# A change to a kernel

A Trainium2 kernel in raw Bass. Each change is traced through the code before it is run; then its result is given, and at the end why.

## The inputs

From the reference program:

~~~python
D_MODEL = 1024
BATCH = 1
SEQ = 512
DEPTH = 2
GRID_W = 64
CTX_LEN = 256
EPS = 1e-6
LRU_WIDTH = D_MODEL // 2
LRU_BLOCKS = 8
LRU_BLOCK_W = LRU_WIDTH // LRU_BLOCKS
LRU_C = 8.0
CONV_W = 4
CONV_LEFT = 2
ATT_HEADS = 4
ATT_DH = 64
ATT_DV = 2 * ATT_DH
ATT_QK_W = ATT_HEADS * 2 * ATT_DH
ATT_WIDTH = ATT_HEADS * ATT_DV
Q_BLOCK = 128
ROPE_BASE = 10000.0
EVEN_IN = 2 * LRU_WIDTH + 2 * ATT_QK_W + ATT_WIDTH
EVEN_MIX = LRU_WIDTH + ATT_WIDTH
S5_GROUP = 16
S5_GROUPS = D_MODEL // S5_GROUP
S5_STATE = 64
S5_CHUNK = 128
N_EXPERTS = 64
TOP_K = 6
D_EXPERT = 256
ROUTED_SCALE = 2.5
MOE_BLOCK = 128
kernel_name = 'hybrid_rglru_diffattn_s5_moe_prefix_dit'
~~~

The reference program's inputs, by name, type and shape:

~~~text
x: float32 [1, 512, 1024]
c: float32 [1, 1024]
ctx: float32 [1, 256, 1024]
c_ctx: float32 [1024]
mod_w: float32 [2, 1024, 6144]
mod_b: float32 [2, 6144]
norm1_g: float32 [2, 1024]
norm2_g: float32 [2, 1024]
ar_w_in: float32 [1, 1024, 2560]
ar_w_out: float32 [1, 1024, 1024]
lru_conv_w: float32 [1, 4, 512]
lru_conv_b: float32 [1, 512]
lru_lam: float32 [1, 2, 512]
lru_r_w: float32 [1, 2, 8, 64, 64]
lru_r_b: float32 [1, 2, 512]
lru_i_w: float32 [1, 2, 8, 64, 64]
lru_i_b: float32 [1, 2, 512]
attn_q_g: float32 [1, 64]
attn_k_g: float32 [1, 64]
attn_lam_q1: float32 [1, 64]
attn_lam_k1: float32 [1, 64]
attn_lam_q2: float32 [1, 64]
attn_lam_k2: float32 [1, 64]
attn_subln_g: float32 [1, 128]
s5_a_re: float32 [1, 2, 64, 64]
s5_a_im: float32 [1, 2, 64, 64]
s5_log_step: float32 [1, 2, 64, 64]
s5_b_re: float32 [1, 2, 64, 64, 16]
s5_b_im: float32 [1, 2, 64, 64, 16]
s5_c_re: float32 [1, 2, 64, 16, 64]
s5_c_im: float32 [1, 2, 64, 16, 64]
s5_d: float32 [1, 1024]
s5_glu_w: float32 [1, 1024, 2048]
s5_glu_b: float32 [1, 2048]
router_w: float32 [2, 1024, 64]
router_bias: float32 [2, 64]
exp_w_gate: float32 [2, 64, 1024, 256]
exp_w_up: float32 [2, 64, 1024, 256]
exp_w_down: float32 [2, 64, 256, 1024]
sh_w_gate: float32 [2, 1024, 256]
sh_w_up: float32 [2, 1024, 256]
sh_w_down: float32 [2, 256, 1024]
~~~

## The kernel

This version passes the check below. Parts that the changes do not touch are left out, as marked.

~~~python
import math
from contextlib import ExitStack
import numpy as np
import concourse.bass as bass
from concourse import mybir
F32, BF16, I32, U32 = mybir.dt.float32, mybir.dt.bfloat16, mybir.dt.int32, mybir.dt.uint32
ALU = mybir.AluOpType
ACT = mybir.ActivationFunctionType
AX = mybir.AxisListType
P = 128
D = 1024
KD = D // P
# ... lines 13 to 16 left out
LAM_INIT = 0.8 - 0.6 * math.exp(-0.3 * 0)
# ... lines 18 to 27 left out
    def wait(self):
        self.eng.wait_ge(self.sem, self.n)
# ... lines 30 to 36 left out
    both = np.stack([np.stack([cos, cos], axis=2), np.stack([-sin, sin], axis=2)], axis=1)
    return np.ascontiguousarray(both.reshape(512, 2, 64).astype(np.float32))
LAT, CTX = 512, 256
NTOK = LAT + CTX
NL, NT0 = LAT // P, NTOK // P
LRU, LF = 512, 4
DH, DV, NH = 64, 128, 4
XLAT, XCTX = 0, LAT + 3
XPAD = LAT + CTX + 6
def mixer0(nc, io, st):
    x = st['x']
    ctx = ExitStack()
    with nc.cleanup_on_exit(), ctx:
        def sb(name, shape, dt=F32):
            return ctx.enter_context(nc.sbuf_tensor(f"{name}_a", shape, dt))
        def sem(name):
            return nc.alloc_semaphore(f"{name}_a")
        hT = sb("hT", [P, KD, NTOK])
        qT, kT = hT[:, 0:NH, :], hT[:, NH:2 * NH, :]
        W = sb("W", [P, 2, KD, 512])
        w_out = W[:].rearrange("p a k (two n) -> p (a k two n)", two=1).rearrange("p (k n) -> p k n", n=D)
        QK = sb("QK", [P, NT0, D])
        o = QK[:, 0:3, :].rearrange("p t d -> p (t d)").rearrange("p (t h d) -> p t h d", h=NH, d=DV)
        ybT = QK[:, 3:6, :].rearrange("p t d -> p (t d)").rearrange("p (h n) -> p h n", n=NTOK)
        V = sb("V", [P, NT0, NH * DV])
        xa = sb("xa", [P, 2, XPAD])
        xc = sb("xc", [P, LF, XPAD])
        gate = sb("gate", [P, LF, NTOK])
        hs = sb("hs", [P, LF, NTOK])
        RIAT = sb("RIAT", [P, 4, 2, NTOK])
        R, I, A, T = (RIAT[:, j] for j in range(4))
        flatR = RIAT[:].rearrange("p a b n -> p (a b) n")
        prob = [[flatR[:, 2 * b + m, :] for m in range(2)] for b in range(2)]
        probT = [flatR[:, 4 + b, :] for b in range(2)]
        sqt = RIAT[:, 3].rearrange("p b n -> p (b n)")
        ident = sb("ident", [P, P])
        g1 = xc[:].rearrange("p f n -> p (f n)")[:, 0:2 * D].rearrange("p (s d) -> p s d", s=2)
        modc = sb("modc", [P, 2, 2, KD])
        gcol = sb("gcol", [P, KD])
        ss = sb("ss", [P, NT0])
        pv = sb("pv", [11, LRU])
        pcol = sb("pcol", [P, LF, 11])
        decay = sb("decay", [P, LF, 2])
        sp1 = sb("sp1", [P, LF, 2])
        sp2 = sb("sp2", [P, LF, 2])
        bd = sb("bd", [P, 2, 2, LF, P])
        rope = sb("rope", [P, NL, 2, DH])
        gqk = sb("gqk", [P, 2, DH])
        ropeg = sb("ropeg", [P, 2, 2, NL, DH])
        lamv = sb("lamv", [P, 4, DH])
        lams = sb("lams", [P, 4])
        qss = sb("qss", [P, NT0, 16])
# ... lines 89 to 95 stand in the diff
        def bank(b, n=512, at=0):
            return ps[:, b * 512 + at:b * 512 + at + n]
        x_in = [sem(f"x_in{t}") for t in range(NT0)]
        small_in, tables_in, rows_in, bd_zero, bd_in, g1_in, wout_in = (sem(n) for n in
                                                             ("small_in", "tables_in", "rows_in", "bd_zero", "bd_in", "g1_in", "wout_in"))
        w_in = [sem(f"w_in{b}") for b in range(2)]
        names = ("ident_done sq_done var_done sd_done hn_done hT_mm hT_act hT_dve pcol_mm pcol_done pads_done xa_mm "
                 "xa_done conv_done gate_mm gate_done lru_mm sig_done at_done b2_done sqrt_done tm_mm tm_done lru_done "
                 "qss_done qsd_done rope_done qkT_mm qkT_act qkT_dve s_mm max_done exp_done p_done pT_mm pT_done "
                 "o_mm o_done oss_done osd_done on_done oT_mm oT_done y_mm y_used decay_e decay_l decay_done "
                 "lam_sum lam_exp chain achain")
        S = {n: sem(n) for n in names.split()}
        block = ctx.enter_context(nc.Block())
        CHUNKS = [LRU, 0, 2 * LRU, 2 * LRU + 512, 2 * LRU + 1024]
        ROUNDS = [(0, 0), (0, 1), (1, 0), (1, 1)]
# ... lines 111 to 116 stand in the diff
                src = io['x'][0, t * P:(t + 1) * P, :] if t < NL else io['ctx'][0, (t - NL) * P:(t - NL + 1) * P, :]
                sp.dma_start(x[:, t, :], src).then_inc(x_in[t], 16)
            for s in range(2):
                sp.dma_start(modc[:, s], io['modrow'][0, s, 0:2 * D].rearrange("(j p k) -> p j k", j=2, k=KD)).then_inc(small_in, 16)
# ... lines 121 to 127 left out
            for c, col in enumerate(CHUNKS):
                if c >= 2:
                    sp.wait_ge(*((S['xa_mm'], LF), (S['gate_mm'], LF), (S['tm_mm'], NT0))[c - 2])
                sp.dma_start(W[:, c % 2], w[:, :, col:col + 512]).then_inc(w_in[c % 2], 16)
                if c == 0:
                    sp.wait_ge(bd_zero, 1)
                    for ri, name in enumerate(('lru_r_w', 'lru_i_w')):
                        for half in range(2):
                            for d in range(2):
                                src = io[name][0, d].rearrange("(f two) a e -> two a f e", two=2)[half]
                                at = slice(64 * half, 64 * half + 64)
                                sp.dma_start(bd[at, ri, d, :, at], src).then_inc(bd_in, 16)
                    sp.dma_start(rope[:], io['rope'].rearrange("(t p) s e -> p t s e", p=P)).then_inc(tables_in, 16)
                    for j, n in enumerate(('attn_q_g', 'attn_k_g')):
                        sp.dma_start(gqk[:, j, :], io[n].to_broadcast([P, DH])).then_inc(tables_in, 16)
                    for j, n in enumerate(('attn_lam_q1', 'attn_lam_q2', 'attn_lam_k1', 'attn_lam_k2')):
                        sp.dma_start(lamv[:, j, :], io[n].to_broadcast([P, DH])).then_inc(tables_in, 16)
                    sp.dma_start(subg[:], io['attn_subln_g'].to_broadcast([P, DV])).then_inc(tables_in, 16)
            sp.wait_ge(S['lru_done'], 8)
            for s in range(2):
                sp.dma_start(g1[:, s, :], io['modrow'][0, s:s + 1, 2 * D:3 * D].to_broadcast([P, D])).then_inc(g1_in, 16)
            sp.wait_ge(S['tm_mm'], 3 * NT0)
            sp.dma_start(w_out, io['ar_w_out'][0].rearrange("(k p) n -> p k n", p=P)).then_inc(wout_in, 16)
        @block.gpsimd
        def _(pool):
            pool.memset(bd[:], 0.0).then_inc(bd_zero, 1)
            pool.memset(ident[:], 0.0).then_inc(S['pads_done'], 1)
            for b in range(2):
                for at, n in ((0, 2), (LAT + 2, 3), (XPAD - 1, 1)):
                    pool.memset(xa[:, b, at:at + n], 0.0).then_inc(S['pads_done'], 1)
# ... lines 158 to 161 left out
        def _(act):
            done = Counter(act, S['achain'])
            for t in range(NT0):
# ... lines 165 to 167 left out
                act.activation(hs[:, 0:2, :].rearrange("p a n -> p (a n)")[:, 0:D], x[:, t, :], ACT.Square,
                               accum_out=ss[:, t:t + 1]).then_inc(S['sq_done'], 1)
            act.wait_ge(S['var_done'], 1)
            act.activation(ss[:], ss[:], ACT.Sqrt).then_inc(S['sd_done'], 1)
            for k in range(1, KD, 2):
                act.wait_ge(S['hT_mm'], k + 1)
                pair = bank(2 * (k % 2), NTOK)
                for s, a, b in ((0, 0, LAT), (1, LAT, NTOK)):
                    act.activation(hT[:, k, a:b], pair[:, a:b], ACT.Identity, bias=modc[:, s, 0, k:k + 1],
                                   scale=modc[:, s, 1, k:k + 1]).then_inc(S['hT_act'], 1)
            act.wait_ge(S['decay_e'], 1)
            done(act.activation(sp2[:], sp2[:], ACT.Exp))
            done.wait()
            act.activation(sp2[:], sp2[:], ACT.Ln, bias=1.0).then_inc(S['decay_l'], 1)
            for f in range(LF):
                act.wait_ge(S['xa_mm'], f + 1)
                if f >= 2:
                    act.wait_ge(S['conv_done'], f - 1)
                else:
                    act.wait_ge(S['pads_done'], 7)
# ... lines 188 to 194 stand in the diff
                act.activation(gate[:, f, :], bank(4 + 2 * (f % 2), NTOK), ACT.Gelu_apprx_tanh).then_inc(S['gate_done'], 1)
            def lru(r):
                d, fp = ROUNDS[r]
                for j in range(2):
                    for ri, dst in enumerate((R, I)):
                        n = r * 4 + j * 2 + ri
                        act.wait_ge(S['lru_mm'], n + 1)
# ... lines 202 to 208 stand in the diff
                for j in range(2):
                    f = 2 * fp + j
                    act.activation(A[:, j, :], R[:, j, :], ACT.Exp, scale=decay[:, f, d:d + 1]).then_inc(S['at_done'], 1)
                act.wait_ge(S['at_done'], 4 * r + 2)
                for j in range(2):
                    f = 2 * fp + j
                    act.activation(R[:, j, :], R[:, j, :], ACT.Tanh, scale=decay[:, f, d:d + 1]).then_inc(S['at_done'], 1)
                act.wait_ge(S['b2_done'], r + 1)
                act.activation(T[:, :, :], T[:, :, :], ACT.Sqrt, scale=-1.0).then_inc(S['sqrt_done'], 1)
            def token_tiles(c):
                for t in range(NT0):
                    n = c * NT0 + t
                    act.wait_ge(S['tm_mm'], n + 1)
                    dst = QK[:, t, c * 512:(c + 1) * 512] if c < 2 else V[:, t, :]
                    act.activation(dst, bank(n % 4), ACT.Copy).then_inc(S['tm_done'], 1)
# ... lines 224 to 243 stand in the diff
                act.wait_ge(S['max_done'], u + 1)
                if u == 0:
                    act.wait_ge(S['lru_done'], 8)
                    act.wait_ge(S['rope_done'], 2)
# ... lines 248 to 268 stand in the diff
            done = Counter(dve, S['chain'])
            dve.wait_ge(small_in, 16 * 3)
            for s in range(2):
                done(dve.scalar_tensor_tensor(out=modc[:, s, 1, :], in0=modc[:, s, 1, :], scalar=1.0, in1=gcol[:],
                                              op0=ALU.add, op1=ALU.mult))
            dve.wait_ge(S['sq_done'], NT0)
            done(dve.tensor_scalar(ss[:], ss[:], 1.0 / D, EPS, ALU.mult, ALU.add))
            done.wait()
            dve.reciprocal(ss[:], ss[:]).then_inc(S['var_done'], 1)
            dve.wait_ge(S['sd_done'], 1)
            for t in range(NT0):
                dve.tensor_scalar(QK[:, t, :], x[:, t, :], ss[:, t:t + 1], None, ALU.mult).then_inc(S['hn_done'], 1)
            for k in range(0, KD, 2):
                dve.wait_ge(S['hT_mm'], k + 1)
                pair = bank(2 * (k % 2), NTOK)
                for s, a, b in ((0, 0, LAT), (1, LAT, NTOK)):
                    dve.tensor_scalar(hT[:, k, a:b], pair[:, a:b], modc[:, s, 1, k:k + 1], modc[:, s, 0, k:k + 1],
                                      ALU.mult, ALU.add).then_inc(S['hT_dve'], 1)
            dve.wait_ge(S['pcol_mm'], 1)
            dve.tensor_copy(pcol[:], bank(4, LF * 11).rearrange("p (f v) -> p f v", v=11)).then_inc(S['pcol_done'], 1)
# ... lines 289 to 294 left out
            dve.sem_inc(S['decay_e'], 1)
# ... lines 296 to 299 left out
            for f in range(LF):
                dve.wait_ge(S['xa_done'], 2 * f + 2)
                src, dst = xa[:, f % 2, :], xc[:, f, 0:XPAD - 3]
# ... lines 303 to 310 left out
            def lru(r):
                d, fp = ROUNDS[r]
                fs = slice(2 * fp, 2 * fp + 2)
                dve.wait_ge(S['conv_done'], LF)
                dve.wait_ge(S['sig_done'], 4 * (r + 1))
                done(dve.tensor_tensor(I[:, :, 0:LAT], I[:, :, 0:LAT], xc[:, fs, XLAT:XLAT + LAT], ALU.mult))
                done(dve.tensor_tensor(I[:, :, LAT:], I[:, :, LAT:], xc[:, fs, XCTX:XCTX + CTX], ALU.mult))
                dve.wait_ge(S['at_done'], 4 * (r + 1))
                done(dve.tensor_tensor(T[:, :, :], A[:, :, :], A[:, :, :], ALU.mult))
                done.wait()
                dve.scalar_tensor_tensor(out=T[:, :, :], in0=T[:, :, :], scalar=1.0, in1=R[:, :, :], op0=ALU.add,
                                         op1=ALU.mult).then_inc(S['b2_done'], 1)
                dve.wait_ge(S['sqrt_done'], r + 1)
                done(dve.tensor_tensor(I[:, :, :], I[:, :, :], T[:, :, :], ALU.mult))
                done.wait()
                dst = hs[:, fs, :] if d == 0 else T
                for a, b in ((LAT, NTOK), (0, LAT)):
                    for j in range(2):
                        if d == 0:
                            at, before = slice(a, b), NTOK - 1
                        else:
                            at, before = slice(b - 1, a - 1 if a else None, -1), LAT
                        done(dve.tensor_tensor_scan(dst[:, j, at], A[:, j, at], I[:, j, at],
                                                    0.0 if a else dst[:, j, before:before + 1], ALU.mult, ALU.add))
                    done.wait()
                if d == 0:
                    dve.sem_inc(S['lru_done'], 2)
                else:
                    done(dve.tensor_tensor(hs[:, fs, :], hs[:, fs, :], T[:, :, :], ALU.add))
                    done.wait()
                    dve.wait_ge(S['gate_done'], LF)
                    dve.tensor_tensor(gate[:, fs, :], gate[:, fs, :], hs[:, fs, :], ALU.mult).then_inc(S['lru_done'], 2)
            def norm_rope(c):
                for t in range(NT0):
                    dve.wait_ge(S['tm_done'], c * NT0 + t + 1)
                    src = QK[:, t, c * 512:(c + 1) * 512]
                    tmp = scratch[:, 0:512]
                    done(dve.tensor_tensor(tmp, src, src, ALU.mult))
                    done.wait()
                    done(dve.tensor_reduce(qss[:, t, 8 * c:8 * c + 8], tmp.rearrange("p (h e) -> p h e", e=DH), AX.X, ALU.add))
                    done.wait()
                done(dve.tensor_scalar(qss[:, :, 8 * c:8 * c + 8], qss[:, :, 8 * c:8 * c + 8], 1.0 / DH, EPS, ALU.mult, ALU.add))
                done.wait()
                dve.reciprocal(qss[:, :, 8 * c:8 * c + 8], qss[:, :, 8 * c:8 * c + 8]).then_inc(S['qss_done'], 1)
            def finish_rope(c):
                dve.wait_ge(S['qsd_done'], c + 1)
                for t in range(NT0):
                    src = QK[:, t, c * 512:(c + 1) * 512].rearrange("p (h e) -> p h e", e=DH)
                    done(dve.tensor_tensor(src, src, qss[:, t:t + 1, 8 * c:8 * c + 8].rearrange("p o h -> p h o")
                                           .to_broadcast([P, 8, DH]), ALU.mult))
                done.wait()
                for t in range(NT0):
                    src = QK[:, t, c * 512:(c + 1) * 512].rearrange("p (h e) -> p h e", e=DH)
                    if t >= NL:
                        done(dve.tensor_tensor(src, src, gqk[:, c:c + 1, :].to_broadcast([P, 8, DH]), ALU.mult))
                        continue
                    tmp = scratch[:, 0:512].rearrange("p (h a s f) -> p h a s f", h=8, a=2, s=2)
                    half = QK[:, t, c * 512:(c + 1) * 512].rearrange("p (h a s f) -> p h a s f", h=8, a=2, s=2)
                    sin = ropeg[:, c, 1, t:t + 1, :].rearrange("p o (a s f) -> p o a s f", a=2, s=2)
                    done.wait()
                    for s in range(2):
                        done(dve.tensor_tensor(tmp[:, :, :, s, :], half[:, :, :, 1 - s, :],
                                               sin[:, :, :, s, :].to_broadcast([P, 8, 2, DH // 4]), ALU.mult))
                    done.wait()
                    done(dve.tensor_tensor(src, src, ropeg[:, c, 0, t:t + 1, :].to_broadcast([P, 8, DH]), ALU.mult))
                    done.wait()
                    done(dve.tensor_tensor(src, src, scratch[:, 0:512].rearrange("p (h e) -> p h e", e=DH), ALU.add))
                done.wait()
                dve.sem_inc(S['rope_done'], 1)
            dve.wait_ge(tables_in, 16 * 8)
            for c in range(2):
                g = gqk[:, c:c + 1, :]
                done(dve.tensor_tensor(ropeg[:, c, 0], rope[:, :, 0, :], g.to_broadcast([P, NL, DH]), ALU.mult))
                for s in range(2):
                    gs = g.rearrange("p o (a s f) -> p o a s f", a=2, s=2)[:, :, :, 1 - s, :].to_broadcast([P, NL, 2, DH // 4])
                    done(dve.tensor_tensor(
                        ropeg[:, c, 1].rearrange("p t (a s f) -> p t a s f", a=2, s=2)[:, :, :, s, :],
                        rope[:, :, 1, :].rearrange("p t (a s f) -> p t a s f", a=2, s=2)[:, :, :, s, :], gs, ALU.mult))
            done(dve.tensor_tensor(lamv[:, 0:2, :], lamv[:, 0:2, :], lamv[:, 2:4, :], ALU.mult))
            done.wait()
# ... lines 391 to 444 stand in the diff
            dve.reciprocal(oss[:], oss[:]).then_inc(S['oss_done'], 1)
            dve.wait_ge(S['osd_done'], 1)
            for t in range(NT0):
                done(dve.tensor_tensor(o[:, t], o[:, t], oss[:, t, :].rearrange("p (h e) -> p h e", e=1)
                                       .to_broadcast([P, NH, DV]), ALU.mult))
                done.wait()
                dve.tensor_tensor(o[:, t], o[:, t], subg[:].rearrange("p (e d) -> p e d", e=1).to_broadcast([P, NH, DV]),
                                  ALU.mult).then_inc(S['on_done'], 1)
            dve.wait_ge(g1_in, 32)
            for t in range(NT0):
# ... lines 455 to 461 stand in the diff
        @block.tensor
        def _(pe):
            pe.wait_ge(S['ident_done'], 1)
            for k in range(KD):
                if k == 0:
                    pe.wait_ge(S['hn_done'], NT0)
                if k >= 2:
                    pe.wait_ge(S['hT_act' if k % 2 else 'hT_dve'], 2 * (k // 2))
                for t in range(NT0):
                    last = pe.transpose(bank(2 * (k % 2), P, t * P), QK[:, t, :].rearrange("p (c k) -> p k c", k=KD)[:, k, :],
                                        ident[:])
                last.then_inc(S['hT_mm'], 1)
            pe.wait_ge(rows_in, 16 * 5)
            for f in range(LF):
                last = pe.transpose(bank(4, 11, f * 11), pv[:, f * P:(f + 1) * P], ident[0:11, 0:11])
# ... lines 477 to 501 stand in the diff
                    pe.wait_ge(bd_in, 16 * 8)
                    pe.wait_ge(S['conv_done'], LF)
# ... lines 504 to 515 stand in the diff
                pe.wait_ge(w_in[c % 2], 16 * (c // 2 + 1))
                for t in range(NT0):
                    n = (c - 2) * NT0 + t
                    if n >= 4:
                        pe.wait_ge(S['tm_done'], n - 3)
                    for k in range(KD):
# ... lines 522 to 533 stand in the diff
                    pe.wait_ge(S['tm_done'], 3 * NT0)
                    pe.wait_ge(S['sig_done'], 16)
                pe.wait_ge(S['rope_done'], c + 1)
                if n >= 4:
                    pe.wait_ge(S['qkT_act' if n % 2 else 'qkT_dve'], n // 2 - 1)
                for t in range(NT0):
                    last = pe.transpose(bank(2 * (n % 4), P, t * P), QK[:, t, c * 512 + h * P:c * 512 + (h + 1) * P], ident[:])
                last.then_inc(S['qkT_mm'], 1)
            pe.wait_ge(S['qkT_act'], 4)
# ... lines 543 to 593 stand in the diff
    return row.rearrange("p (c a k) -> p c a k", a=2, k=KD // 2)
def x_rows(row):
    return row.rearrange("p (a c k) -> p c a k", a=2, k=KD // 2)
def moe_blocks(nc, io, st, layer, n_tok, ctx_tiles):
    NT = n_tok // P
    NE = io['exp_w_gate'].shape[1]
    MAXB = NT
    ctx = ExitStack()
    with nc.cleanup_on_exit(), ctx:
        def sb(name, shape, dt=F32):
            return ctx.enter_context(nc.sbuf_tensor(f"{name}_l{layer}", shape, dt))
# ... lines 605 to 608 left out
        ident = sb("ident", [P, P])
        row_base = sb("row_base", [P, 1])
        moe_route(nc, io, st, layer, n_tok, ctx_tiles, rank, pick_rhs, iota_slot, table, ident, row_base)
        moe_loop(nc, io, st, layer, n_tok, rank, pick_rhs, iota_slot, table, ident, row_base)
        moe_combine(nc, io, st, layer, n_tok, ctx_tiles)
def moe_route(nc, io, st, layer, n_tok, ctx_tiles, rank, pick_rhs, iota_slot, table, ident, row_base):
    NT = n_tok // P
    NE = io['exp_w_gate'].shape[1]
# ... lines 617 to 620 left out
    with nc.cleanup_on_exit(), ctx:
        def sb(name, shape, dt=F32):
            return ctx.enter_context(nc.sbuf_tensor(f"{name}_r{layer}", shape, dt))
# ... lines 624 to 628 left out
        scale = sb("scale", [P, streams, D])
        shift = sb("shift", [P, streams, D])
        h = sb("h", [P, NT, D])
        hT = sb("hT", [P, KD, n_tok])
# ... lines 633 to 645 left out
        gate = sb("gate", [P, NT, NE])
# ... lines 647 to 695 left out
        y_mm = sem("y_mm")
# ... lines 697 to 704 left out
        def _(sp):
            mr = io['modrow'][layer]
            sp.dma_start(gain[:], io['norm2_g'][layer:layer + 1, :].to_broadcast([P, D])).then_inc(modload, 16)
            for s in range(streams):
                sp.dma_start(scale[:, s, :], mr[s:s + 1, 4 * D:5 * D].to_broadcast([P, D])).then_inc(modload, 16)
# ... lines 710 to 757 left out
        def _(act):
# ... lines 759 to 762 left out
            for t in range(NT):
                if t:
                    act.wait_ge(sq_done, t)
                act.activation(junk[:], x[:, t, :], ACT.Square, accum_out=ss[:, t:t + 1]).then_inc(sq_done, 1)
            act.wait_ge(var_done, 1)
            act.activation(ss[:], ss[:], ACT.Sqrt).then_inc(sqrt_done, 1)
            for t in range(NT):
                for half in range(2):
                    act.wait_ge(trans_done, 2 * t + half + 1)
                    act.activation(hT[:, 4 * half:4 * half + 4, t * P:(t + 1) * P],
                                   pT[:, half].rearrange("p (k c) -> p k c", c=P), ACT.Copy).then_inc(hT_done, 1)
            act.wait_ge(logit_done, NT)
            act.activation(aff[:], pL[:, 0:NT * NE].rearrange("p (t e) -> p t e", e=NE), ACT.Sigmoid).then_inc(aff_done, 1)
# ... lines 776 to 781 left out
            for t in range(NT):
# ... lines 783 to 785 left out
                act.activation(hidT[:], pHT[:], ACT.Copy).then_inc(hidT_done, 1)
                act.wait_ge(y_mm, t + 1)
                if t >= 2:
                    act.wait_ge(y_out[t % 2], 16 * (t // 2))
                act.activation(ysh[:, t % 2, :], pY[:], ACT.Copy).then_inc(y_done, 1)
        @block.vector
        def _(dve):
# ... lines 793 to 802 left out
            dve.reciprocal(ss[:], ss[:]).then_inc(var_done, 1)
# ... lines 804 to 894 left out
            for kind in range(2):
                at = slice(4 * kind + 1, 4 * kind + 2)
# ... lines 897 to 902 left out
        def _(pe):
# ... lines 904 to 927 left out
            def down(t):
# ... lines 929 to 942 left out
                last.then_inc(y_mm, 1)
# ... lines 944 to 959 left out
def moe_loop(nc, io, st, layer, n_tok, rank, pick_rhs, iota_slot, table, ident, row_base):
    NT = n_tok // P
    NE = io['exp_w_gate'].shape[1]
# ... lines 963 to 971 left out
    with nc.cleanup_on_exit(), ctx:
        def sb(name, shape, dt=F32):
            return ctx.enter_context(nc.sbuf_tensor(f"{name}_m{layer}", shape, dt))
# ... lines 975 to 1003 left out
        S = [{n: sem(f"{n}_{s}") for n in
              ("onehot_done gate_sum id_sum idx_mm idx_done pool_go xT_mm xT_done gu_mm silu_done hid_done hidT_mm hidT_done y_mm y_done").split()}
             for s in "wn"]
# ... lines 1007 to 1012 left out
        W, N = S
        def count(eng, kind):
            at = 4 * kind + 2
# ... lines 1016 to 1028 left out
        def _(sp):
# ... lines 1030 to 1036 left out
            def down(kind, i, b):
                slot = b % (WIDE_RING, NARROW_RING)[kind]
                e = expert(sp, kind, i)
                sp.wait_ge(S[kind]['y_mm'], i + 1)
                rows = ("e (p k) n -> p (e k) n", "e (k p) n -> p (e k) n")[kind]
# ... lines 1042 to 1047 left out
        def _(pool):
            last_row = pool.to_reg(n_tok - 1)
            last_half = pool.to_reg(2 * n_tok - 1)
            def gather_wide(b):
                pool.sem_inc(W['pool_go'], 1)
# ... lines 1053 to 1200 left out
        def _(pe):
# ... lines 1202 to 1208 left out
            def rows_wide(b, half):
                rows = xg_w[b % 3][:].rearrange("p (a c k) -> p a k c", a=2, k=KD // 2)
# ... lines 1211 to 1213 left out
            def rows_narrow(b):
                rows = xg_n[b % 3][:].rearrange("p (c k) -> p k c", k=KD // 2)
# ... lines 1216 to 1278 left out
            pe.sem_inc(W['y_mm'], WIDE_RING)
            pe.sem_inc(N['gu_mm'], NARROW_RING)
            pe.sem_inc(N['y_mm'], NARROW_RING)
# ... lines 1282 to 1338 left out
SG, SI, SP_, SL = 64, 16, 64, 8
# ... lines 1340 to 1346 left out
def prepare(nc, io):
    NC = 6 * D // 512
    ctx = ExitStack()
    with nc.cleanup_on_exit(), ctx:
        def sb(name, shape, dt=F32):
            return ctx.enter_context(nc.sbuf_tensor(f"{name}_p", shape, dt))
# ... lines 1353 to 1357 left out
        row = [sb(f"row{b}", [P, 128]) for b in range(3)]
        fold = sb("fold", [P, 2, 4 * 6 * D // P])
        ident = sb("ident", [P, P])
# ... lines 1361 to 1385 left out
        S = {n: sem(n) for n in names.split()}
        w_in = [sem(f"w_in{b}") for b in range(3)]
        row_out = [sem(f"row_out{b}") for b in range(3)]
        w_out = [sem(f"w_out{b}") for b in range(2)]
# ... lines 1390 to 1437 left out
        def _(act):
# ... lines 1439 to 1444 left out
            for kind, n in ORDER:
# ... lines 1446 to 1468 left out
                for half in range(2):
                    at = 2 * n + half
# ... lines 1471 to 1620 left out
        def _(pe):
# ... lines 1622 to 1627 left out
            for kind, n in ORDER:
# ... lines 1629 to 1646 left out
                for half in range(2):
                    at = 2 * n + half
# ... lines 1649 to 1666 left out
                    for d, k0, c0 in ((1, 1, 0), (0, 0, 7 * SI)):
                        for part in range(2):
                            for g in range(4):
                                last = pe.matmul(pK[32 * g:32 * g + SI, c0:c0 + SL * SI], Bd[d][:, part, n * GB + 4 * half + g, :],
                                                 Wt[h][:, part, 4 * half + g, k0:k0 + SL, :].rearrange("p k i -> p (k i)"),
                                                 start=(d == 1 and part == 0), stop=(d == 0 and part == 1),
                                                 skip_group_check=True)
                    last.then_inc(S['kt_mm'], 1)
def s5_mixer(nc, io, st):
    NCL, NCC = 64, 32
    NCK = NCL + NCC
# ... lines 1678 to 1680 left out
    with nc.cleanup_on_exit(), ctx:
        def sb(name, shape, dt=F32):
            return ctx.enter_context(nc.sbuf_tensor(f"{name}_s", shape, dt))
        def sem(name):
            return nc.alloc_semaphore(f"{name}_s")
        XS = sb("XS", [P, SL * D])
        X = XS[0:NCK].rearrange("p (t d) -> p t d", t=SL)
        SV = XS[:].rearrange("p (a g c) -> p a g c", a=2, g=SG)
        Zc = X[0:NCL]
        UV = sb("UV", [P, (NCK * SG) + NCK * 2 * SG])
        U = UV[:, 0:NCK * SG].rearrange("p (g c) -> p g c", c=NCK)
# ... lines 1692 to 1707 left out
        ident = sb("ident", [P, P])
        gb = x[:, NL:NL + 2, :].rearrange("p t d -> p (t d)")
        g1 = UV[:, KD * 2 * D:KD * 2 * D + D]
# ... lines 1711 to 1715 left out
        S = {n: sem(n) for n in names.split()}
        r_in = [sem(f"r_in{b}") for b in range(3)]
        w_in = [sem(f"w_in{b}") for b in range(2)]
# ... lines 1719 to 1773 left out
        def _(act):
            act.wait_ge(S['x_in'], 16)
            for s in range(SL):
                if s:
                    act.wait_ge(S['sq_done'], s)
                act.activation(UV[0:NCK, 0:D], X[:, s, :], ACT.Square,
                               accum_out=ss[:, s:s + 1]).then_inc(S['sq_done'], 1)
# ... lines 1781 to 1807 left out
        def _(dve):
# ... lines 1809 to 1829 left out
            for j in range(4):
# ... lines 1831 to 1833 left out
                dst = U[:, j * 16:(j + 1) * 16, :].rearrange("p (b g) c -> p b g c", b=4)
# ... lines 1835 to 1899 left out
        def _(pe):
# ... lines 1901 to 1907 left out
            for j in range(4):
# ... lines 1909 to 1912 left out
                for g in range(16):
                    at = (j % 2) * 2048 + (g // 4) * 512 + (g % 4) * NCK
# ... lines 1915 to 2018 left out
~~~

## The check

Each version is built for the chip and then run in the instruction-level simulator with its race detector on. The run must end, and the outputs must be finite and agree with the reference within bounds. A version can fail by a data race, a semaphore race, a deadlock, NaN or inf, wrong values, a read of memory that it has not written, or a refusal by the build. The simulator fills memory that was never written with NaN and refuses most reads of bytes that still belong to an earlier tile. The race detector takes semaphore waits and drains, with what follows from them, as order. Queue order serves between TensorE's matmuls and transposes, except in the row-tile case below; on another engine it does not order a compute instruction's write after an earlier compute instruction's read, whatever the distance. It also counts as data races, when nothing orders them, two engines on one PSUM bank and 32-partition quadrant, reads included; two matmuls from different row tiles of one tiling mode into one bank and quadrant; and two Pool instructions in which different Q7 cores both read or both write the same 16 partitions, the cores being counted from each operand's start partition. A wait on an engine's compute instruction covers its earlier compute instructions. Most reads of SBUF or PSUM bytes last written under another tensor's name are refused, padding included.

## Change 1, to the kernel above

~~~diff
--- before.py
+++ after.py
@@ -89,7 +89,8 @@
         nmax = sb("nmax", [P, 2, 2])
         nmx = sb("nmx", [P, 2, 2])
         den = sb("den", [P, 2, 2])
-        rden = sb("rden", [P, 2, 2])
+        rden = sb("rden", [P, 4, 2])
+        ratio = sb("ratio", [P, 2])
         subg = sb("subg", [P, DV])
         oss = sb("oss", [P, NT0, NH])
         ps = ctx.enter_context(nc.psum_tensor("ps_a", [P, 8 * 512], F32))
@@ -111,6 +112,12 @@
         UNITS = [(t, h) for t in range(NT0) for h in range(NH)]
         def key0(t):
             return 0 if t < NL else LAT
+        def lru_bank(n):
+            return 4 + 2 * ((n + (n < 4)) % 2)
+        def scored(u):
+            return bank(3 * (u % 2), 2 * NTOK).rearrange("p (m n) -> p m n", m=2)
+        def attended(u):
+            return bank(7, DV, 256 + DV * (u % 2))
         @block.sync
         def _(sp):
             for t in range(NT0):
@@ -188,7 +195,7 @@
                 pair = bank(4 + 2 * (f % 2), NTOK)
                 act.activation(xa[:, f % 2, 2:2 + LAT], pair[:, 0:LAT], ACT.Copy).then_inc(S['xa_done'], 1)
                 act.activation(xa[:, f % 2, LAT + 5:LAT + 5 + CTX], pair[:, LAT:NTOK], ACT.Copy).then_inc(S['xa_done'], 1)
-            for f in range(LF):
+            def gelu(f):
                 act.wait_ge(S['gate_mm'], f + 1)
                 if f == 0:
                     act.wait_ge(S['hn_done'], NT0)
@@ -202,7 +209,7 @@
                         if r:
                             act.wait_ge(S['lru_done'], 2 * r)
                         f = 2 * fp + j
-                        act.activation(dst[:, j, :], bank(4 + 2 * (n % 2), NTOK), ACT.Sigmoid,
+                        act.activation(dst[:, j, :], bank(lru_bank(n), NTOK), ACT.Sigmoid,
                                        bias=pcol[:, f, 7 + 2 * ri + d:8 + 2 * ri + d]).then_inc(S['sig_done'], 1)
                 act.wait_ge(S['sig_done'], 4 * (r + 1))
                 act.wait_ge(S['decay_done'], 1)
@@ -224,20 +231,21 @@
             def qk_deviation(j):
                 act.wait_ge(S['qss_done'], j + 1)
                 act.activation(qss[:, :, 8 * j:8 * j + 8], qss[:, :, 8 * j:8 * j + 8], ACT.Sqrt).then_inc(S['qsd_done'], 1)
+            gelu(0)
             lru(0)
-            token_tiles(0)
+            for f in range(1, LF):
+                gelu(f)
             lru(1)
-            token_tiles(1)
-            qk_deviation(0)
-            lru(2)
+            for c in range(2):
+                token_tiles(c)
+                qk_deviation(c)
+                lru(2 + c)
             token_tiles(2)
-            qk_deviation(1)
-            lru(3)
+            act.wait_ge(S['lam_sum'], 1)
+            act.activation(lams[:, 0:2], lams[:, 0:2], ACT.Exp).then_inc(S['lam_exp'], 1)
             for n in range(1, 8, 2):
                 act.wait_ge(S['qkT_mm'], n + 1)
                 act.activation(hT[:, n, :], bank(2 * (n % 4), NTOK), ACT.Copy).then_inc(S['qkT_act'], 1)
-            act.wait_ge(S['lam_sum'], 1)
-            act.activation(lams[:, 0:2], lams[:, 0:2], ACT.Exp).then_inc(S['lam_exp'], 1)
             def exps(u):
                 t, _ = UNITS[u]
                 k0 = key0(t)
@@ -248,21 +256,21 @@
                 if u >= 2:
                     act.wait_ge(S['pT_mm'], u - 1)
                 for m in range(2):
-                    act.activation(prob[u % 2][m][:, k0:], bank(2 * m, NTOK)[:, k0:], ACT.Exp, bias=nmx[:, u % 2, m:m + 1],
+                    act.activation(prob[u % 2][m][:, k0:], scored(u)[:, m, k0:], ACT.Exp, bias=nmx[:, u % 2, m:m + 1],
                                    scale=DH ** -0.5, accum_out=den[:, u % 2, m:m + 1]).then_inc(S['exp_done'], 1)
             exps(0)
             for u, (t, _) in enumerate(UNITS):
+                if u + 1 < len(UNITS):
+                    exps(u + 1)
                 act.wait_ge(S['pT_mm'], u + 1)
                 if u >= 2:
                     act.wait_ge(S['o_mm'], u - 1)
-                act.activation(probT[u % 2][:, key0(t):], bank(4, NTOK)[:, key0(t):], ACT.Copy).then_inc(S['pT_done'], 1)
-                if u + 1 < len(UNITS):
-                    exps(u + 1)
+                act.activation(probT[u % 2][:, key0(t):], bank(6, NTOK)[:, key0(t):], ACT.Copy).then_inc(S['pT_done'], 1)
             act.wait_ge(S['oss_done'], 1)
             act.activation(oss[:], oss[:], ACT.Sqrt).then_inc(S['osd_done'], 1)
             for t in range(NT0):
                 act.wait_ge(S['oT_mm'], t + 1)
-                act.activation(ybT[:, :, t * P:(t + 1) * P], bank(t % 2).rearrange("p (h n) -> p h n", n=P),
+                act.activation(ybT[:, :, t * P:(t + 1) * P], bank(4 + t % 3).rearrange("p (h n) -> p h n", n=P),
                                ACT.Copy).then_inc(S['oT_done'], 1)
         @block.vector
         def _(dve):
@@ -391,54 +399,55 @@
             dve.tensor_reduce(lams[:, 0:2], lamv[:, 0:2, :], AX.X, ALU.add).then_inc(S['lam_sum'], 1)
             scratch = xa[:, 0, :]
             lru(0)
-            norm_rope(0)
             lru(1)
-            norm_rope(1)
-            finish_rope(0)
-            lru(2)
-            finish_rope(1)
-            lru(3)
+            for c in range(2):
+                norm_rope(c)
+                finish_rope(c)
+                lru(2 + c)
+            dve.wait_ge(S['lam_exp'], 1)
+            done(dve.tensor_tensor(lams[:, 2:3], lams[:, 1:2], lams[:, 0:1], ALU.subtract))
+            done.wait()
+            done(dve.tensor_scalar_add(lams[:, 3:4], lams[:, 2:3], -LAM_INIT))
+            done(dve.tensor_scalar(subg[:], subg[:], 1.0 - LAM_INIT, None, ALU.mult))
+            done.wait()
             for n in range(0, 8, 2):
                 dve.wait_ge(S['qkT_mm'], n + 1)
                 dve.tensor_copy(hT[:, n, :], bank(2 * (n % 4), NTOK)).then_inc(S['qkT_dve'], 1)
-            dve.wait_ge(S['lam_exp'], 1)
-            done(dve.tensor_tensor(lams[:, 2:3], lams[:, 1:2], lams[:, 0:1], ALU.subtract))
-            done.wait()
-            done(dve.tensor_scalar_add(lams[:, 3:4], lams[:, 2:3], -LAM_INIT))
-            done(dve.tensor_scalar(subg[:], subg[:], 1.0 - LAM_INIT, None, ALU.mult))
-            done.wait()
             def maxes(u):
                 k0 = key0(UNITS[u][0])
                 dve.wait_ge(S['s_mm'], u + 1)
-                done(dve.tensor_reduce(nmax[:, u % 2, :], bank(0, 2048).rearrange("p (m n) -> p m n", m=2)[:, :, k0:NTOK],
-                                       AX.X, ALU.max))
+                done(dve.tensor_reduce(nmax[:, u % 2, :], scored(u)[:, :, k0:NTOK], AX.X, ALU.max))
                 done.wait()
                 dve.tensor_scalar(nmx[:, u % 2, :], nmax[:, u % 2, :], -DH ** -0.5, None, ALU.mult).then_inc(S['max_done'], 1)
             def out_tile(u):
                 t, h = UNITS[u]
                 dve.wait_ge(S['o_mm'], u + 1)
-                dve.tensor_copy(o[:, t, h, :], bank(6 + u % 2, DV)).then_inc(S['o_done'], 1)
+                done(dve.tensor_scalar(o[:, t, h, :], attended(u), rden[:, u % 4, 0:1], None, ALU.mult))
+                done.wait()
+                dve.sem_inc(S['o_done'], 1)
+                if h == NH - 1:
+                    sq = xa[:, 1, 0:NH * DV].rearrange("p (h d) -> p h d", d=DV)
+                    done(dve.tensor_tensor(sq, o[:, t], o[:, t], ALU.mult))
+                    done.wait()
+                    done(dve.tensor_reduce(oss[:, t, :], sq, AX.X, ALU.add))
             maxes(0)
+            maxes(1)
             for u, (t, h) in enumerate(UNITS):
                 k0, b = key0(t), u % 2
                 dve.wait_ge(S['exp_done'], 2 * u + 2)
-                done(dve.reciprocal(rden[:, b, :], den[:, b, :]))
-                done.wait()
-                done(dve.tensor_scalar(prob[b][1][:, k0:], prob[b][1][:, k0:], rden[:, b, 1:2], lams[:, 3:4],
-                                       ALU.mult, ALU.mult))
-                done.wait()
-                dve.scalar_tensor_tensor(out=prob[b][0][:, k0:], in0=prob[b][0][:, k0:], scalar=rden[:, b, 0:1],
-                                         in1=prob[b][1][:, k0:], op0=ALU.mult, op1=ALU.add).then_inc(S['p_done'], 1)
-                if u:
-                    out_tile(u - 1)
-                if u + 1 < len(UNITS):
-                    maxes(u + 1)
-            out_tile(len(UNITS) - 1)
-            dve.wait_ge(S['o_done'], len(UNITS))
-            sq = flatR[:, 0:4, :].rearrange("p a n -> p (a n)").rearrange("p (t h d) -> p t h d", h=NH, d=DV)
-            done(dve.tensor_tensor(sq, o, o, ALU.mult))
-            done.wait()
-            done(dve.tensor_reduce(oss[:], sq, AX.X, ALU.add))
+                done(dve.reciprocal(rden[:, u % 4, :], den[:, b, :]))
+                done.wait()
+                done(dve.scalar_tensor_tensor(out=ratio[:, b:b + 1], in0=rden[:, u % 4, 1:2], scalar=lams[:, 3:4],
+                                              in1=den[:, b, 0:1], op0=ALU.mult, op1=ALU.mult))
+                done.wait()
+                dve.scalar_tensor_tensor(out=prob[b][0][:, k0:], in0=prob[b][1][:, k0:], scalar=ratio[:, b:b + 1],
+                                         in1=prob[b][0][:, k0:], op0=ALU.mult, op1=ALU.add).then_inc(S['p_done'], 1)
+                if u + 2 < len(UNITS):
+                    maxes(u + 2)
+                if u >= 2:
+                    out_tile(u - 2)
+            for u in range(len(UNITS) - 2, len(UNITS)):
+                out_tile(u)
             done.wait()
             done(dve.tensor_scalar(oss[:], oss[:], 1.0 / DV, EPS, ALU.mult, ALU.add))
             done.wait()
@@ -455,7 +464,7 @@
                 s = 1 if t >= NL else 0
                 dve.wait_ge(S['y_mm'], t + 1)
                 tmp = flatR[:, 4 + 2 * (t % 2):6 + 2 * (t % 2), :].rearrange("p a n -> p (a n)")[:, 0:D]
-                dve.tensor_tensor(tmp, bank(2 + 2 * (t % 2), D), g1[:, s, :], ALU.mult).then_inc(S['y_used'], 1)
+                dve.tensor_tensor(tmp, bank(2 * (t % 2), D), g1[:, s, :], ALU.mult).then_inc(S['y_used'], 1)
                 dve.wait_ge(S['y_used'], t + 1)
                 done(dve.tensor_tensor(x[:, t, :], x[:, t, :], tmp, ALU.add))
             done.wait()
@@ -477,25 +486,24 @@
             last.then_inc(S['pcol_mm'], 1)
             pe.wait_ge(S['hT_act'], KD)
             pe.wait_ge(S['hT_dve'], KD)
-            def feature_chunk(c, mm, before):
-                pe.wait_ge(w_in[c % 2], 16 * (c // 2 + 1))
-                for f in range(LF):
-                    before(f)
-                    for a, b in ((0, LAT), (LAT, NTOK)):
-                        for k in range(KD):
-                            last = pe.matmul(bank(4 + 2 * (f % 2), b - a, a), W[:, c % 2, k, f * P:(f + 1) * P], hT[:, k, a:b],
-                                             start=(k == 0), stop=(k == KD - 1))
-                    last.then_inc(mm, 1)
+            def feature(c, f, mm):
+                for a, b in ((0, LAT), (LAT, NTOK)):
+                    for k in range(KD):
+                        last = pe.matmul(bank(4 + 2 * (f % 2), b - a, a), W[:, c % 2, k, f * P:(f + 1) * P], hT[:, k, a:b],
+                                         start=(k == 0), stop=(k == KD - 1))
+                last.then_inc(mm, 1)
             def before_xa(f):
                 if f == 0:
                     pe.wait_ge(S['pcol_done'], 1)
                 if f >= 2:
                     pe.wait_ge(S['xa_done'], 2 * (f - 1))
             def before_gate(f):
-                if f < 2:
-                    pe.wait_ge(S['xa_done'], 2 * (f + 3))
+                if f == 0:
+                    pe.wait_ge(S['xa_done'], 6)
+                elif f < 3:
+                    pe.wait_ge(S['sig_done'], f + 2)
                 else:
-                    pe.wait_ge(S['gate_done'], f - 1)
+                    pe.wait_ge(S['gate_done'], 2)
             def lru(r):
                 d, fp = ROUNDS[r]
                 if r == 0:
@@ -504,12 +512,16 @@
                 for j in range(2):
                     for ri in range(2):
                         n, f = r * 4 + j * 2 + ri, 2 * fp + j
-                        if n < 2:
-                            pe.wait_ge(S['gate_done'], n + 3)
+                        if n == 0:
+                            pe.wait_ge(S['xa_done'], 2 * LF)
+                        elif n == 1:
+                            pe.wait_ge(S['gate_done'], 1)
+                        elif n in (4, 5):
+                            pe.wait_ge(S['gate_done'], n - 1)
                         else:
                             pe.wait_ge(S['sig_done'], n - 1)
                         for at, x0, size in ((0, XLAT, LAT), (LAT, XCTX, CTX)):
-                            last = pe.matmul(bank(4 + 2 * (n % 2), size, at), bd[:, ri, d, f, :], xc[:, f, x0:x0 + size],
+                            last = pe.matmul(bank(lru_bank(n), size, at), bd[:, ri, d, f, :], xc[:, f, x0:x0 + size],
                                              start=True, stop=True)
                         last.then_inc(S['lru_mm'], 1)
             def token_chunk(c):
@@ -522,12 +534,22 @@
                         last = pe.matmul(bank(n % 4), hT[:, k, t * P:(t + 1) * P], W[:, c % 2, k, :],
                                          start=(k == 0), stop=(k == KD - 1))
                     last.then_inc(S['tm_mm'], 1)
-            feature_chunk(0, S['xa_mm'], before_xa)
-            feature_chunk(1, S['gate_mm'], before_gate)
-            for r in range(3):
-                lru(r)
-                token_chunk(2 + r)
+            pe.wait_ge(w_in[0], 16)
+            for f in range(LF):
+                before_xa(f)
+                feature(0, f, S['xa_mm'])
+            pe.wait_ge(w_in[1], 16)
+            for f in range(LF):
+                before_gate(f)
+                feature(1, f, S['gate_mm'])
+                if f == 0:
+                    lru(0)
+            lru(1)
+            token_chunk(2)
+            lru(2)
+            token_chunk(3)
             lru(3)
+            token_chunk(4)
             for n in range(8):
                 c, h = divmod(n, NH)
                 if n == 0:
@@ -543,51 +565,68 @@
             pe.wait_ge(S['qkT_dve'], 4)
             def scores(u):
                 t, h = UNITS[u]
-                if u:
-                    pe.wait_ge(S['exp_done'], 2 * u)
+                if u >= 2:
+                    pe.wait_ge(S['exp_done'], 2 * (u - 1))
                 for m in range(2):
                     at = slice(64 * m, 64 * m + 64)
-                    for a, b in (((0, LAT),) if t < NL else ()) + ((LAT, NTOK),):
-                        last = pe.matmul(bank(2 * m, b - a, a), qT[at, h, t * P:(t + 1) * P], kT[at, h, a:b],
-                                         start=True, stop=True)
+                    split = LAT - 256 * m
+                    for a, b in ((0, split), (split, NTOK)) if t < NL else ((LAT, NTOK),):
+                        last = pe.matmul(scored(u)[:, m, a:b], qT[at, h, t * P:(t + 1) * P], kT[at, h, a:b], start=True, stop=True)
                 last.then_inc(S['s_mm'], 1)
-            scores(0)
-            for u, (t, h) in enumerate(UNITS):
-                if u + 1 < len(UNITS):
-                    scores(u + 1)
-                pe.wait_ge(S['p_done'], u + 1)
-                if u:
-                    pe.wait_ge(S['pT_done'], u)
+            def attend(u):
+                t, h = UNITS[u]
                 keys = range(0 if t < NL else NL, NT0)
-                for kt in keys:
-                    last = pe.transpose(bank(4, P, kt * P), prob[u % 2][0][:, kt * P:(kt + 1) * P], ident[:])
-                last.then_inc(S['pT_mm'], 1)
                 pe.wait_ge(S['pT_done'], u + 1)
                 if u >= 2:
                     pe.wait_ge(S['o_done'], u - 1)
                 for kt in keys:
-                    last = pe.matmul(bank(6 + u % 2, DV), probT[u % 2][:, kt * P:(kt + 1) * P], V[:, kt, h * DV:(h + 1) * DV],
+                    last = pe.matmul(attended(u), probT[u % 2][:, kt * P:(kt + 1) * P], V[:, kt, h * DV:(h + 1) * DV],
                                      start=(kt == keys[0]), stop=(kt == NT0 - 1))
                 last.then_inc(S['o_mm'], 1)
-            for t in range(NT0):
+            scores(0)
+            scores(1)
+            for u, (t, h) in enumerate(UNITS):
+                if u + 2 < len(UNITS):
+                    scores(u + 2)
+                pe.wait_ge(S['p_done'], u + 1)
+                if u:
+                    pe.wait_ge(S['pT_done'], u)
+                for kt in range(0 if t < NL else NL, NT0):
+                    last = pe.transpose(bank(6, P, kt * P), prob[u % 2][0][:, kt * P:(kt + 1) * P], ident[:])
+                last.then_inc(S['pT_mm'], 1)
+                if u:
+                    attend(u - 1)
+            attend(len(UNITS) - 1)
+            def project(t, branch):
+                for n in range(2):
+                    for k in range(LF * branch, LF * branch + LF):
+                        rows = gate[:, k, t * P:(t + 1) * P] if k < LF else ybT[:, k - LF, t * P:(t + 1) * P]
+                        last = pe.matmul(bank(2 * (t % 2) + n), rows, w_out[:, k, n * 512:(n + 1) * 512],
+                                         start=(k == 0), stop=(k == 7), skip_group_check=True)
+                if branch:
+                    last.then_inc(S['y_mm'], 1)
+            def turn(t):
                 pe.wait_ge(S['on_done'], t + 1)
-                if t >= 2:
-                    pe.wait_ge(S['oT_done'], t - 1)
+                if t >= 3:
+                    pe.wait_ge(S['oT_done'], t - 2)
                 for h in range(NH):
-                    last = pe.transpose(bank(t % 2, P, h * P), o[:, t, h, :], ident[:])
+                    last = pe.transpose(bank(4 + t % 3, P, h * P), o[:, t, h, :], ident[:])
                 last.then_inc(S['oT_mm'], 1)
             pe.wait_ge(wout_in, 16)
             pe.wait_ge(S['lru_done'], 8)
+            pe.wait_ge(S['exp_done'], 2 * len(UNITS))
+            for t in range(2):
+                project(t, 0)
+            for t in range(3):
+                turn(t)
             for t in range(NT0):
-                pe.wait_ge(S['oT_done'], t + 1)
                 if t >= 2:
                     pe.wait_ge(S['y_used'], t - 1)
-                for n in range(2):
-                    for k in range(8):
-                        rows = gate[:, k, t * P:(t + 1) * P] if k < LF else ybT[:, k - LF, t * P:(t + 1) * P]
-                        last = pe.matmul(bank(2 + 2 * (t % 2) + n), rows, w_out[:, k, n * 512:(n + 1) * 512],
-                                         start=(k == 0), stop=(k == 7))
-                last.then_inc(S['y_mm'], 1)
+                    project(t, 0)
+                pe.wait_ge(S['oT_done'], t + 1)
+                project(t, 1)
+                if t + 3 < NT0:
+                    turn(t + 3)
 UNROLL, AHEAD, ROWS = 6, 4, 80
 WIDE_RING, NARROW_RING = 2, 3
 def by_feature(row):
~~~

### Trace

1. Hunks in order.
 - Allocations: `rden` becomes [P,4,2] and `ratio` [P,2] is new.
 - Helpers: `lru_bank(n)`; `scored(u)`, 1536 columns at bank 0 or bank 3; `attended(u)`, in bank 7 at column 256 or 384.
 - ACT: `gelu(f)` is split around `lru(0)`; token tiles, `qk_deviation` and `lru` are reordered; the lam exp moves earlier; `exps(u+1)` runs before the probT copy; that copy reads from bank 6; ybT comes from banks 4 to 6.
 - DVE: reordered rounds, `maxes` two ahead, `ratio` folded into P, `out_tile` two behind with squares in `xa[:, 1]`, and y read from banks 0 to 3.
 - PE: `feature`, new `before_gate` and lru waits, `scores` two ahead, transposes into bank 6, `attend` one behind, and `project` and `turn`.

2. LRU and gate banks. `4 + 2 * ((n + (n < 4)) % 2)` gives n=0:6, 1:4, 2:6, 3:4, 4:4, 5:6, 6:4. Gate f uses 4,6,4,6. PE order is gate0(4), n0(6), n1(4), n2(6), n3(4), gate1(6), gate2(4), gate3(6), n4(4), n5(6).
 - gate0 waits `xa_done` 6, so xa f=2 has left bank 4.
 - n0 waits `xa_done` 8, so bank 6 is free; n1 waits `gate_done` 1; n2 and n3 wait `sig_done` 1 and 2.
 - gate1 waits `sig_done` 3 (n2 read), gate2 waits 4 (n3 read), and gate3 waits `gate_done` 2.
 - n4 waits `gate_done` 3 and n5 waits 4; n6 waits `sig_done` 5. The last, n=15, waits `sig_done` 14, which covers n=13 in the same bank.
 Every reuse is covered.

3. Could the reordered rounds lock? ACT does gelu(0), lru(0), gelu 1 to 3, lru(1), then tiles(0), deviation(0), lru(2), tiles(1), deviation(1), lru(3), tiles(2). PE supplies gate0, lru0, gate1-3, lru1, chunk2, lru2, chunk3, lru3, chunk4 in the same order. DVE does lru0, lru1, norm/finish(0), lru2, norm/finish(1), lru3. `deviation(c)` needs `qss_done` c+1 from `norm_rope(c)`, whose `tm_done` comes from the preceding tiles. The DMA of chunk 4 waits `tm_mm` 6, reached in chunk 2. There is no cycle. DVE waits `lam_exp` before the qkT copies, while ACT issues that exp before its own qkT waits, and `lam_sum` is raised before `lru(0)`. This also closes.

4. Scores, u=0 (t=0). `scored(0)` is columns 0 to 1535, with m=0 at 0..767 and m=1 at 768..1535. For m=0 `split` is 512, so the matmuls write 0..511 (bank 0) and 512..767 (bank 1). For m=1 `split` is 256, so they write 768..1023 (bank 1) and 1024..1535 (bank 2). No matmul crosses a bank, so size is legal.
 The question is what shares bank 1. The operands are `qT[at, h, ...]` and `kT[at, h, a:b]` with `at = slice(64 * m, 64 * m + 64)`. m=0 contracts over partitions 0-63 and m=1 over 64-127, which are two different row tiles of the 64-row mode. The m=0 second matmul writes bank 1 columns 0..255 and the m=1 first matmul, the very next instruction, writes bank 1 columns 256..511. Both outputs span all 128 partitions, hence every quadrant.
 Between them stands no wait; `last.then_inc(S['s_mm'], 1)` comes only after both m. The Trainium skill's PSUM page says different row tiles may not access one bank at the same time, that software must synchronise them, and that such a pair in one bank × quadrant raises a collision. The check removes TensorE queue order across row tiles. The removed code used `bank(2 * m, ...)`, giving banks 0-1 and 2-3, so the pair never met. This is a data race on the first unit.

5. A middle and a late unit. For u=1, `scored` starts at bank 3; m=0 writes banks 3 and 4 and m=1 writes banks 4 and 5, so bank 4 is shared again. For t=4 (u=16) only 512..767 and 1280..1535 are written, banks 1 and 2, so context units are clean. The fault stands for u=0..15.

6. Bank 7. `bank(6, P, kt * P)` for kt=4,5 falls at bank 7 columns 0..255, and `attended(u)` is bank 7 columns 256..511. The columns are disjoint, but the bank and quadrants are equal. PE at u=1 transposes unit 1, then calls `attend(0)`, whose only waits are `pT_done` 1 and no o_done. ACT, having `pT_mm` 2, copies `bank(6, NTOK)` for unit 1 meanwhile. That reads bank 7 while PE writes it in `attend(0)`. `pT_done` 2 would order them, but PE asks for it only in the next trip. This is a second unordered pair, between two engines.

7. DVE against PE in bank 7. `out_tile(0)` waits `o_mm` 1 and reads `attended(0)`. PE meanwhile goes on to trip 2, whose transposes wait `p_done` 3 and `pT_done` 2. DVE increments `p_done` for u=2 before it calls `out_tile(0)`, so PE may write bank 7 while DVE reads it. A third unordered pair.
 ACT's unit 2 copy may also overlap DVE's read there.

8. Ratio arithmetic. P0 + P1·(lam·den0/den1), times 1/den0 in `out_tile`, equals P0/den0 + lam·P1/den1, matching the removed form. `rden` has four slots and is read two units late, in `out_tile`, whose `done.wait()` covers that read, so unit u+4 cannot overwrite it early. `den[:, b, 0:1]` is overwritten by `exps(u+2)`, which waits `max_done` u+3, raised after `p_done` for u and after `done.wait()` for ratio. Closed.

9. Squares. `xa[:, 1, 0:512]` fits XPAD = 774 and was written earlier under `xa`. The next square is preceded by several `done.wait()` calls, so the earlier reduce has finished. Closed.

10. Tail. y uses banks 0-3 and the turns use banks 4-6. `project` waits `exp_done` 48; the DVE `maxes` reads precede those exps. `turn` at t=3 waits `oT_done` 1 for bank 4. y reuse at t=2 waits `y_used` 1. The start flag at k=0 falls on one bank per n, so splitting k in two halves keeps the sums. Clean.

11. Weighing. The arithmetic, the semaphore counts and the new order hold. The first fault met is step 4, present at u=0 on every schedule because nothing but TensorE queue order separates two row tiles in bank 1. Steps 6 and 7 follow in bank 7. The forecast is a data race reported as a PSUM bank conflict.

Verdict before the run: it fails with a data race (chance of passing: 3 in 100).

### Result

The version failed with a data race.

~~~text
PsumBankConflict: PSUM bank conflict (core 0): PE WRITE(ps_a) and the earlier PE WRITE(ps_a) both use PSUM bank 1, partitions 0-31, and nothing orders them: the earlier instruction is PE instruction #1705 and engine PE is only synchronized with PE instructions through #1703. PSUM collision: two Tensor Engine matmuls from different row tiles (stationary operands at SBUF partitions 0 and 64, tiling mode 64x128) write the same PSUM bank quadrant (partitions 0-127 and 0-127) without ordering. The PE array runs different row tiles of one tiling mode concurrently; on trn2 this is NRT error 1004 (PSUM_COLLISION) at 4 or more fp32 columns per matmul and silently wrong sums at 1-2 columns.
Prior Instruction I-3983 :  PE Matmult out=[dt.float32@ps_a_set+512:[[4096, 128], [1, 256]]] in=[dt.float32@hT_a_set+3584:[[6144, 64], [1, 256]], dt.float32@hT_a_set:[[6144, 64], [1, 128]]] start_tensor_calc=True stop_tensor_calc=True tile_size=(64, 128) tile_position=(0, 0) 
Current Instruction I-3984 :  PE Matmult out=[dt.float32@ps_a_set+768:[[4096, 128], [1, 256]]] in=[dt.float32@hT_a_set+396288:[[6144, 64], [1, 256]], dt.float32@hT_a_set+393216:[[6144, 64], [1, 128]]] start_tensor_calc=True stop_tensor_calc=True tile_size=(64, 128) tile_position=(64, 0) 
~~~

## Trying a fix

Step 4 names it: I-3983 (tile row 0, `ps_a` +512) and I-3984 (row 64, +768) meet in bank 1 of unit 0. This repair puts a PE wait between the two `m` halves. Steps 6 and 7, in bank 7, get waits too: in this layout all 4096 PSUM columns are taken.

~~~diff
--- before.py
+++ after.py
@@ -105,5 +105,5 @@
                  "qss_done qsd_done rope_done qkT_mm qkT_act qkT_dve s_mm max_done exp_done p_done pT_mm pT_done "
                  "o_mm o_done oss_done osd_done on_done oT_mm oT_done y_mm y_used decay_e decay_l decay_done "
-                 "lam_sum lam_exp chain achain")
+                 "lam_sum lam_exp chain achain s_half")
         S = {n: sem(n) for n in names.split()}
         block = ctx.enter_context(nc.Block())
@@ -571,13 +571,15 @@
                     at = slice(64 * m, 64 * m + 64)
                     split = LAT - 256 * m
+                    if m:
+                        pe.wait_ge(S['s_half'], u + 1)
                     for a, b in ((0, split), (split, NTOK)) if t < NL else ((LAT, NTOK),):
                         last = pe.matmul(scored(u)[:, m, a:b], qT[at, h, t * P:(t + 1) * P], kT[at, h, a:b], start=True, stop=True)
-                last.then_inc(S['s_mm'], 1)
+                    last.then_inc(S['s_mm' if m else 's_half'], 1)
             def attend(u):
                 t, h = UNITS[u]
                 keys = range(0 if t < NL else NL, NT0)
-                pe.wait_ge(S['pT_done'], u + 1)
-                if u >= 2:
-                    pe.wait_ge(S['o_done'], u - 1)
+                pe.wait_ge(S['pT_done'], min(u + 2, len(UNITS)))
+                if u:
+                    pe.wait_ge(S['o_done'], u)
                 for kt in keys:
                     last = pe.matmul(attended(u), probT[u % 2][:, kt * P:(kt + 1) * P], V[:, kt, h * DV:(h + 1) * DV],
@@ -592,4 +594,6 @@
                 if u:
                     pe.wait_ge(S['pT_done'], u)
+                if u >= 2:
+                    pe.wait_ge(S['o_done'], u - 1)
                 for kt in range(0 if t < NL else NL, NT0):
                     last = pe.transpose(bank(6, P, kt * P), prob[u % 2][0][:, kt * P:(kt + 1) * P], ident[:])
~~~

The `s_half` wait orders the row tiles. In bank 7, unit u's transposes now follow `out_tile(u - 2)`, ACT's copy precedes `attend(u - 1)`, and the last `attend` follows `out_tile(22)`. The new waits could lock, but `out_tile(u - 2)` needs only `scores(u + 2)` and `attend(u - 2)`, both issued earlier on PE. The remaining risks are one more semaphore and a fault in the tail, which the stopped run never reached. Chance of passing: 85 in 100.

The patched version passed the check.

The run confirms that the waits order the row tiles in banks 1 and 4 and the accesses to bank 7, and that they lock nothing. It tested no hunk alone, and no chip ran it. The patch cures the fault. Its `s_half` wait is not needed in context units, where the maps use different banks. It gives up overlap between `attend(u - 1)` and the copy of unit u. The forecast's "needs only" is false: DVE also waits `exp_done` 2 * u + 2 before `out_tile(u - 2)`.

## Why change 1 failed

The deciding rule is in the Trainium skill's PSUM page and in the message: different row tiles of one tiling mode may not write one bank and quadrant unordered. Queue order does not serve there. Before the change, `bank(2 * m, ...)` kept the two maps in separate banks. A chip would be harmed too: at 256 fp32 columns per matmul the page gives error 1004, measured at 4 or more.

The trace in hindsight. The forecast of the change was right, by the reported cause. Step 4 decided it: its columns, row tiles and bank match the message.

Of the faults in steps 4, 6 and 7, the failing run confirms step 4's only, because it stopped before the bank 7 pairs of steps 6 and 7 were reached. Those follow from the printed code, and the patched version orders them as well. Its pass does not show separately that the bank 7 waits were needed. No deciding step rested on left-out lines.

To carry over. When the outputs of matmuls from different row tiles of one tiling mode are moved or packed in PSUM, list the banks and quadrants that each matmul writes. Look for two row tiles in one bank and quadrant with no completion wait that orders them.
